# A change to a kernel

A Trainium2 kernel in raw Bass. Each change is traced through the code before it is run; then its result is given, and at the end why.

## The inputs

From the reference program:

~~~python
D_MODEL = 1024
BATCH = 1
SEQ = 1024
DEPTH = 1
DEC_BATCH = 8
DEC_SEQ = 16
PAST_LEN = 256
CHUNK = 64
N_HEADS_A = 16
HEAD_DIM = 64
D_ATT = N_HEADS_A * HEAD_DIM
D_RNN = D_MODEL
N_RNN_BLOCKS = 16
RNN_BLOCK = D_RNN // N_RNN_BLOCKS
CONV_WIDTH = 4
RGLRU_C = 8.0
N_GROUPS = 4
EXPERTS_PER_GROUP = 8
N_EXPERTS = N_GROUPS * EXPERTS_PER_GROUP
TOP_K = 2
D_EXPERT = 512
Q_BLOCK = 128
MOE_BLOCK = 128
FORGET_BIAS_INIT = 2.0
EPS = 1e-6
D_IN = 3 * D_ATT + N_HEADS_A + 2 * D_RNN
SPLITS = [D_ATT, 2 * D_ATT, 3 * D_ATT, 3 * D_ATT + N_HEADS_A, 3 * D_ATT + N_HEADS_A + D_RNN]
kernel_name = 'fox_rglru_hmoe_stream_step'
~~~

The reference program's inputs, by name, type and shape:

~~~text
x_prompt: float32 [1, 1024, 1024]
x_sample: float32 [8, 16, 1024]
cache_k: float32 [1, 8, 256, 16, 64]
cache_v: float32 [1, 8, 256, 16, 64]
cache_logf: float32 [1, 8, 256, 16]
state_conv: float32 [1, 8, 3, 1024]
state_h: float32 [1, 8, 1024]
c_prompt: float32 [1, 1024]
c_sample: float32 [8, 1024]
w_mod: float32 [1, 1024, 6144]
b_mod: float32 [1, 6144]
norm1: float32 [1, 1024]
w_in: float32 [1, 1024, 5136]
b_f: float32 [1, 16]
conv_w: float32 [1, 4, 1024]
conv_b: float32 [1, 1024]
w_r: float32 [1, 16, 64, 64]
b_r: float32 [1, 1024]
w_i: float32 [1, 16, 64, 64]
b_i: float32 [1, 1024]
rglru_lambda: float32 [1, 1024]
w_gate: float32 [1, 1024, 2048]
b_gate: float32 [1, 2048]
w_pa: float32 [1, 1024, 1024]
w_pb: float32 [1, 1024, 1024]
w_out: float32 [1, 1024, 1024]
norm2: float32 [1, 1024]
w_rg: float32 [1, 1024, 4]
b_rg: float32 [1, 4]
w_re: float32 [1, 1024, 32]
b_re: float32 [1, 32]
w1: float32 [1, 32, 1024, 512]
w3: float32 [1, 32, 1024, 512]
w2: float32 [1, 32, 512, 1024]
norm_f: float32 [1024]
~~~

## The kernel

This version passes the check below. Parts that the changes do not touch are left out, as marked.

~~~python
from contextlib import ExitStack
import concourse.bass as bass
from concourse import mybir
from concourse.alu_op_type import AluOpType as ALU
F32 = mybir.dt.float32
I32 = mybir.dt.int32
U32 = mybir.dt.uint32
F32R = mybir.dt.float32r
ACT = mybir.ActivationFunctionType
AX_X = mybir.AxisListType.X
P = 128
D = 1024
CH = D // P
# ... lines 14 to 16 left out
TOK = SEQ + SMP
# ... lines 18 to 21 left out
H, HD = 16, 64
NC_ = DB + 1
G3 = 3
NG = TOK // G3
# ... lines 26 to 35 left out
R_CW, R_CB, R_BR, R_BI, R_LAM, R_BG, R_H0, R_CV = 0, 4, 5, 6, 7, 8, 10, 18
NR = 42
class Steps:
    def __init__(self, eng, sem):
        self.eng, self.sem, self.base, self.n = eng, sem, 0, 0
# ... lines 41 to 47 left out
def trunk(nc, a, o):
    (y_p, y_s, k_p, v_p, lf_p, cv_p, h_p, k_s, v_s, lf_s, cv_s, h_s) = o
    with ExitStack() as ctx:
        sems = {}
        def sem(name):
            if name not in sems:
                sems[name] = nc.alloc_semaphore(name=name)
            return sems[name]
# ... lines 56 to 101 left out
        pT = sb("pT", [P, CH, NR])
# ... lines 103 to 115 left out
        PS = ctx.enter_context(nc.psum_tensor("PS", [P, 8, 512], F32))
# ... lines 117 to 155 left out
        h_place = {what: k for k, what in enumerate(h_order)}
# ... lines 157 to 162 left out
        wvh = [part(f"wv_hi{j}", n, 4096, CH, 512) for j, n in enumerate(("weights", "region4"))]
        wvl = [part(f"wv_lo{j}", n, 0, CH, 512) for j, n in enumerate(("weights", "region4"))]
# ... lines 165 to 184 left out
        mn, ls, rl = small[:, 16:32], small[:, 32:48], small[:, 48:64]
# ... lines 186 to 194 left out
        def cache_in(e, n, rows_, name):
            v, r = cache_at[n], rows_.rearrange("(t p) h d -> p t (h d)", p=P)
            for k in range(2):
                half = r[:, k, :] if len(v.shape) == 3 else r[:, k, :].rearrange("p (x n) -> p x n", x=v.shape[2])
                e.dma_start(v[:, k], half).then_inc(sem(name), 16)
# ... lines 200 to 218 left out
        hrow = qTs[:].rearrange("p c n -> p (c n)")[0:36, :]
# ... lines 220 to 223 left out
        wmh = [part(f"wm_hi{s}", "weights", 2048 * s + 1024, CH, P) for s in range(4)] + [part("wm_hi4", "region4", 2368 + 2 * TOK, CH, P)]
        wml = [part(f"wm_lo{s}", "weights", 2048 * s, CH, P) for s in range(4)] + [kT_lo]
        oa = view(R4, 0, CH, NG)
# ... lines 227 to 229 left out
        sg = [[view(mixtmp, 2 * NG * x + NG * q, NG) for q in range(2)] for x in range(4)]
        tm = [[t.rearrange("p c n -> p (c n)")[:, NG * q:NG * (q + 1)] for q in range(2)] for t in (kTs, qTs[:])]
        LEAD = 3
        XS = G3 * CH
        mix_order = [("gate", x, q) for x in range(LEAD) for q in range(2)]
        for x in range(XS):
            mix_order.append(("ob", x, 1))
            if x + LEAD < XS:
                mix_order += [("gate", x + LEAD, 0), ("gate", x + LEAD, 1)]
            mix_order.append(("oa", x, 0))
        first_slots = (0, 1, 4, 0, 1, 4)
        mix_slot = [first_slots[k] if k < 2 * LEAD else {"ob": 2 * (x in (XS - 3, XS - 1)), "oa": 1 + 2 * (x in (XS - 3, XS - 1)), "gate": 2 + q}[kind] for k, (kind, x, q) in enumerate(mix_order)]
        mix_turn = [mix_slot[:k].count(mix_slot[k]) for k in range(len(mix_order))]
        mix_place = {what: k for k, what in enumerate(mix_order)}
        wo_first = {k: 2 * n for n, k in enumerate(k for k, what in enumerate(mix_order) if what[0] != "gate" and what[1] in (XS - 5, XS - 4))}
# ... lines 245 to 251 stand in the diff
            return whole[:, :, off:off + width]
        wo = [columns(view(R2, 0, CH, TOK), 512 * k, 512) for k in range(2)]
        wol = [columns(hTl, 512 * k, 512) for k in range(2)]
        woh = [columns(obl, 0, 512), part("wo_hi1", "weights", 4096, CH, 512)]
        def pieces(chunk, off, width):
            return view(R1, 0, CH, TOK)[:, chunk:chunk + D // width, off:off + width]
        G1, A2 = ([pieces(4 * k + 2 * q, 0, 512) for k in range(2)] for q in range(2))
# ... lines 259 to 324 left out
        ewl = [part(f"ew_lo{u}", n, UNIT * k, 4, 512) for u, (n, _, k) in enumerate(raw_at)]
        ewh = [part(f"ew_hi{u}", n, UNIT * k, 4, 512) for u, (n, k) in enumerate(hi_at)]
# ... lines 327 to 345 left out
        y01 = [[view(R, D * t, D) for t in range(PT_)] + [view(WR, D * k, D)] for k, R in enumerate((R1, R2))]
# ... lines 347 to 358 left out
        copy, tt, ts, stt = nc.vector.tensor_copy, nc.vector.tensor_tensor, nc.vector.tensor_scalar, nc.vector.scalar_tensor_tensor
        act, mm, tr = nc.scalar.activation, nc.tensor.matmul, nc.tensor.transpose
        def lo_of(eng, lo, x, hi):
            return eng.tensor_tensor(lo, x, hi.bitcast(F32), ALU.subtract)
        def product3(out, lh, ll, rh, rl, ready=None):
            for c in range(CH):
                if ready:
                    ready(c)
# ... lines 367 to 372 stand in the diff
                last = mm(out, lhs(c), rhs(c), start=c == 0, stop=c == CH - 1)
            return last
        with nc.Block() as block:
            @block.sync
            def _(e):
                def rows_in(t):
                    e.dma_start(xt[t], cut(xs if t == PT_ else xp[t * P:(t + 1) * P, :], xt[t])).then_inc(sem(f"x_in{t}"), 16)
# ... lines 380 to 398 left out
                e.dma_start(prow[R_BG:R_BG + 2, :], a["b_gate"].rearrange("a (r d) -> (a r) d", r=2)).then_inc(sem("p_in"), 16)
# ... lines 400 to 453 left out
            def _(e):
# ... lines 455 to 463 left out
                for q in range(4):
                    rows_ = slice(32 * q, 32 * q + 32)
                    e.tensor_copy(fold[rows_, :], ident[rows_, 32 * q:32 * q + NC_]).then_inc(sem("fold"), 1)
# ... lines 467 to 482 left out
            def _(e):
# ... lines 484 to 486 left out
                act(csig, crow, ACT.Sigmoid).then_inc(sem("c_sig"), 1)
                def rms_tile(t):
# ... lines 489 to 493 left out
                    act(rms1[:, t:t + 1], ssq1[:, t:t + 1], ACT.Sqrt, scale=1.0 / D, bias=eps).then_inc(sem("rms"), 1)
                def put_x(t):
                    e.wait_ge(sem("xn_T"), t + 1)
                    act(xT[:, :, t * P:(t + 1) * P], banks(turn_bank[t], 2).rearrange("p (c n) -> p c n", c=CH), ACT.Copy).then_inc(sem("xc_A"), 1)
                def put_h(k):
# ... lines 499 to 503 left out
                    act(hTh[:, c, cols], xT[:, c, cols], ACT.Identity, scale=A1[:, c, 0:1], bias=B1[:, c, 0:1]).then_inc(sem("h_hi"), 1)
                def split_v(n, k):
                    e.wait_ge(sem(f"wv_in{n}{k}"), 16)
                    act(wvh[n][:, 2 * k:2 * k + 2, :], wv[n][:, 2 * k:2 * k + 2, :], ACT.Copy).then_inc(sem("wv_hi"), 1)
                def put_v(q):
                    n, t = divmod(q, NT)
                    e.wait_ge(sem("v_mm"), q + 1)
                    act(vtok[:, t, 512 * n:512 * (n + 1)], PS[:, v_bank(q), :], ACT.Copy).then_inc(sem("v_evA"), 1)
# ... lines 512 to 539 left out
                act(hTh[:, :, SEQ:TOK], h_samp.rearrange("p (c n) -> p c n", c=CH), ACT.Copy).then_inc(sem("h_hi"), 1)
# ... lines 541 to 543 left out
                act(wfh, wf, ACT.Copy).then_inc(sem("wf_hi"), 1)
# ... lines 545 to 548 left out
                for n in range(G3):
                    e.wait_ge(sem("f_mm"), n + 1)
                    act(fz[:, n * NG:(n + 1) * NG], PS[0:H, 4 + n, 0:NG], ACT.Identity, bias=bf[:]).then_inc(sem("fz"), 1)
                e.wait_ge(sem("pT"), 1)
                act(t8[:], pT[:, :, R_LAM], ACT.Abs).then_inc(sem("sp"), 1)
# ... lines 554 to 560 left out
                act(t8[:], t8[:], ACT.Ln, bias=ones[:, 0:1]).then_inc(sem("sp"), 1)
                e.wait_ge(sem("fa"), 2)
                act(fa, fa, ACT.Ln, bias=ones[0:H, 0:1]).then_inc(sem("fa"), 1)
                for q in range(NT + 1, 2 * NT, 2):
                    put_v(q)
                    if q == NT + 3:
                        e.wait_ge(sem("w0_in"), 32)
                        act(wqh, wq, ACT.Copy).then_inc(sem("w0_hi"), 1)
                        e.wait_ge(sem("lf"), 1)
                        act(wkh, wk, ACT.Copy).then_inc(sem("w0_hi"), 1)
                    if q == NT + 5:
                        e.wait_ge(sem("clf_ps"), 1)
                        act(Fs[:, :, 0:PAST], banks(4, 4, H).rearrange("p (b n) -> p b n", b=DB), ACT.Copy).then_inc(sem("Fs_old"), 1)
                for n in range(G3):
                    e.wait_ge(sem("q0_mm"), n + 1)
                    act(qb[0][:, n * NG:(n + 1) * NG], PS[:, 4 + n, 0:NG], ACT.Copy, scale=-(HD ** -0.5)).then_inc(sem("q0_ev"), 1)
                e.wait_ge(sem("wq_in"), 16)
                act(wqh, wq, ACT.Copy).then_inc(sem("qk_hi"), 1)
            @block.vector
            def _(e):
# ... lines 581 to 676 left out
                copy(pT[:].rearrange("p c r -> p (c r)"), PS[:, 7, 0:CH * NR]).then_inc(sem("pT"), 1)
# ... lines 678 to 690 left out
                ts(sp4, pT[:, :, R_LAM], -1.0, 0.0, ALU.mult, ALU.max).then_inc(sem("spd"), 1)
# ... lines 692 to 713 left out
            def _(e):
# ... lines 715 to 817 left out
                for q in range(NT, 2 * NT):
                    v_product(q)
                    if q == NT + 2:
                        e.wait_ge(sem("lf"), 1)
                        e.wait_ge(sem("pT"), 1)
# ... lines 823 to 834 left out
                for g in range(2 * G3):
# ... lines 836 to 841 left out
                    wl, wh = (wkl, wkh) if keys else (wql, wqh)
# ... lines 843 to 856 left out
        def width(g):
# ... lines 858 to 868 left out
        use = ({}, {})
# ... lines 870 to 904 left out
        MOD_SETS = ((0, 4, 1, 0), (4, 8, 1, 0), (8, 12, 1, 1), (12, 16, 7, 1))
# ... lines 906 to 914 left out
        with nc.Block() as block:
            @block.sync
            def _(e):
# ... lines 918 to 1045 left out
                def panel_in(k):
                    kind, x, q = mix_order[k]
                    if mix_turn[k]:
                        e.wait_ge(sem(f"wm_mm{mix_slot[k]}"), mix_turn[k])
                    elif mix_slot[k] < 2:
                        e.wait_ge(sem(("xb_mm", "gb_mm")[mix_slot[k]]), CH * 3)
# ... lines 1052 to 1057 left out
                    e.dma_start(wm[mix_slot[k]], w[:, :, x % CH * P + off:(x % CH + 1) * P + off]).then_inc(sem(f"wm_in{mix_slot[k]}"), 16)
                def group(n):
                    if n:
                        e.wait_ge(*panel_used(mix_place["oa", n * CH - 1, 0]))
# ... lines 1062 to 1065 left out
                    e.dma_start(oa, oa_d.rearrange("(c p) t -> p c t", p=P)[:, :, n * NG:(n + 1) * NG]).then_inc(sem("oa_in"), 16)
# ... lines 1067 to 1069 left out
                for x in range(XS):
# ... lines 1071 to 1090 left out
                    if x == 2 * CH + 4:
                        e.wait_ge(*panel_used(mix_place["ob", 2 * CH - 1, 1]))
                        for j in range(2):
                            e.wait_ge(sem(f"mix_st{j}"), CH // 2 * 16)
                        for j in range(2):
                            e.dma_start(mt[j], mix_tile(j * P)).then_inc(sem(f"mt_first{j}"), 16)
                e.wait_ge(*panel_used(mix_place["gate", XS - 1, 1]))
# ... lines 1098 to 1101 left out
                e.dma_start(mix_d[(CH - 1) * P:CH * P, 2 * NG:3 * NG], tm[1][0]).then_inc(sem("mix_st_last"), 16)
            @block.gpsimd
            def _(e):
# ... lines 1105 to 1148 left out
                def pads(i, j):
                    m = i * 2 + j
                    e.wait_ge(sem(f"conv{j}"), i)
                    e.tensor_copy(xbs[j][:, :, 0:3], pT[:, bass.ds(m, 1), R_CV:NR].rearrange("p a (b k) -> p (a b) k", b=DB)).then_inc(sem(f"xpad{j}"), 1)
# ... lines 1153 to 1169 left out
                def split_m(k):
                    e.wait_ge(sem(f"wm_hi{mix_slot[k]}"), mix_turn[k] + 1)
                    lo_of(e, wml[mix_slot[k]], wm[mix_slot[k]], wmh[mix_slot[k]]).then_inc(sem(f"wm_lo{mix_slot[k]}"), 1)
                split_m(0)
                e.wait_ge(sem(f"wm_in{mix_slot[3]}"), mix_turn[3] * 16 + 16)
                e.tensor_copy(wmh[mix_slot[3]], wm[mix_slot[3]]).then_inc(sem(f"wm_hi{mix_slot[3]}"), 1)
# ... lines 1176 to 1178 left out
                def row_sum(n, i, j):
                    e.wait_ge(sem(f"mixd{j}"), n * CH // 2 + i + 1)
                    e.tensor_tensor(tm[j][0], tm[j][0], tm[j][1], ALU.add).then_inc(sem(f"mixa{j}"), 1)
                    e.reg_mov(count, n * CH // 2 + i + 1)
                    e.wait_ge(sem("hrow"), 1)
                    e.wait_ge(sem(f"mixa{j}"), count)
                    e.dma_start(mix_d[bass.ds(i * 256 + j * P, P), n * NG:(n + 1) * NG], tm[j][0]).then_inc(sem(f"mix_st{j}"), 16)
# ... lines 1186 to 1191 left out
            def _(e):
                count = e.alloc_register("count")
                def split_qk(p, keys):
                    e.wait_ge(sem("wk_in" if keys else "wq_in"), p * 16)
                    act(wkh if keys else wqh, wk if keys else wq, ACT.Copy).then_inc(sem("qk_hi"), 1)
                def put_q(p, n, turn):
# ... lines 1198 to 1200 left out
                    act(qb[p % 2][:, n * NG:(n + 1) * NG], PS[:, 7, 0:NG], ACT.Copy, scale=-(HD ** -0.5)).then_inc(sem("q_ev"), 1)
# ... lines 1202 to 1205 left out
                def exps(g, hh):
                    u, row = 2 * (g % PT_) + hh, probs_of(g, hh)
                    e.wait_ge(sem(f"ttr{hh}"), g + 1)
                    act(row, row, ACT.Exp, scale=-1.0, bias=mn[:, u:u + 1], accum_out=ls[:, u:u + 1]).then_inc(sem(f"exp{hh}"), 1)
                def put_keys_out(p):
# ... lines 1211 to 1213 left out
                    act(kst[:, 4:8, :], PS[:, 5, :].rearrange("p (t n) -> p t n", t=4), ACT.Copy).then_inc(sem("ev1"), 1)
                def put_turned(w, c):
# ... lines 1216 to 1218 left out
                    act(PTb[c][1][:, 0:m], PS[:, 5, 0:m], ACT.Copy).then_inc(sem("ev1"), 1)
                def put_out(g):
# ... lines 1221 to 1225 left out
                    act(ob[s][:, (1 - k % 2) * P:(2 - k % 2) * P], PS[:, 6, (g % 4) * P:(g % 4 + 1) * P], ACT.Copy).then_inc(sem("ot_ev"), 1)
# ... lines 1227 to 1259 left out
                def put_keys(b):
                    e.wait_ge(sem("kc_ps"), 2 * b + 1)
                    act(kcT[b % 2][:, 0:4, 0:PAST], banks(0, 2).rearrange("p (c n) -> p c n", c=4), ACT.Copy).then_inc(sem("kc_A"), 1)
                def exps(b, g):
                    q = 2 * (b % 2) + g
                    e.wait_ge(sem("s_ttr"), 2 * b + g + 1)
                    act(sS[b % 2][:, g, :], sS[b % 2][:, g, :], ACT.Exp, scale=-1.0, bias=mn[:, q:q + 1], accum_out=ls[:, q:q + 1]).then_inc(sem("s_exp"), 1)
                def put_probs(b, g):
                    e.wait_ge(sem("s_tp"), 2 * b + g + 1)
                    act(PTs[b % 2][:, g, :, :], PS[:, 6, 0:3 * P].rearrange("p (k n) -> p k n", k=3), ACT.Copy).then_inc(sem("s_ptA"), 1)
                def put_values(b):
                    e.wait_ge(sem("spv"), b + 1)
                    act(osb[b % 2].rearrange("p g n -> p (g n)"), PS[:, 7, 0:256], ACT.Copy).then_inc(sem("o_ev"), 1)
                def put_o(b):
                    e.wait_ge(sem("ot2_mm"), b + 1)
                    act(oas[0:HD, :, b * DS:(b + 1) * DS], PS[0:HD, 7, 256:512].rearrange("p (c n) -> p c n", c=CH)[:, :, 0:DS], ACT.Copy).then_inc(sem("so_A"), 1)
# ... lines 1276 to 1305 left out
                def split_x(k, m):
                    e.wait_ge(sem(f"wx_in{k}"), m * 16 + 16)
                    act(wxh[k], wx[k], ACT.Copy).then_inc(sem(f"wx_hi{k}"), 1)
# ... lines 1309 to 1312 left out
                def gates(i, j, after_sigmoids):
                    m = i * 2 + j
                    e.wait_ge(sem("scan"), m)
                    for n in range(G3):
# ... lines 1317 to 1320 left out
                        cols = slice(n * NG, (n + 1) * NG)
                        act(rr[:, cols], PS[:, b, 0:NG], ACT.Sigmoid, bias=pT[:, bass.ds(m, 1), R_BR]).then_inc(sem("sig"), 1)
                        act(ii[:, cols], PS[:, b + 1, 0:NG], ACT.Sigmoid, bias=pT[:, bass.ds(m, 1), R_BI]).then_inc(sem("sig"), 1)
# ... lines 1324 to 1334 left out
                def split_m(k):
                    e.wait_ge(sem(f"wm_in{mix_slot[k]}"), mix_turn[k] * 16 + 16)
                    act(wmh[mix_slot[k]], wm[mix_slot[k]], ACT.Copy).then_inc(sem(f"wm_hi{mix_slot[k]}"), 1)
                def step(new, old, more=True):
                    if new:
# ... lines 1340 to 1343 left out
                        for n in range(G3):
                            e.wait_ge(sem("xb_mm"), m * 3 + n + 1)
                            if n < 2:
                                act(xbuf[j][:, 3 + n * NG:3 + (n + 1) * NG], PS[:, n, 0:NG], ACT.Copy).then_inc(sem(f"xb_ev{j}"), 1)
                            else:
                                act(xbuf[j][:, 3 + n * NG:3 + SEQ], PS[:, n, 0:SEQ - n * NG], ACT.Copy).then_inc(sem(f"xb_ev{j}"), 1)
                                act(xbs[j][:, :, 3:3 + DS], PS[:, n, SEQ - n * NG:NG].rearrange("p (b t) -> p b t", b=DB), ACT.Copy).then_inc(sem(f"xb_ev{j}"), 1)
                    def next_weights():
                        if new and more:
                            split_x(0, m + 1)
                        elif new:
# ... lines 1355 to 1363 left out
                            act(gel[j][:, n * NG:(n + 1) * NG], PS[:, 3 + n, 0:NG], ACT.Gelu_apprx_tanh).then_inc(sem(f"gb_ev{j}"), 1)
                        if more:
                            split_x(1, m + 1)
                e.wait_ge(sem("bw_zero2"), 2)
                step((0, 0), None)
                with e.Fori(0, CH // 2 - 1) as i:
                    step((i, 1), (i, 0))
                    step((i + 1, 0), (i, 1))
# ... lines 1372 to 1381 stand in the diff
                        e.wait_ge(sem("ri_mm"), 2 * (CH - 1) + n + 1)
                    else:
                        e.wait_ge(sem("ri_done1"), CH // 2)
                    cols = slice(n * NG, (n + 1) * NG)
                    act(rr[:, cols], PS[:, b, 0:NG], ACT.Sigmoid, bias=pT[:, CH - 1, R_BR:R_BR + 1]).then_inc(sem("sig"), 1)
                    act(ii[:, cols], PS[:, b + 1, 0:NG], ACT.Sigmoid, bias=pT[:, CH - 1, R_BI:R_BI + 1]).then_inc(sem("sig"), 1)
                def split_oa(n):
                    e.wait_ge(sem("oa_in"), n * 16 + 16)
                    if n == 0:
                        e.wait_ge(sem("wm_mm4"), 2)
                    for c in range(0, CH, 2):
                        act(oah[:, c:c + 2, :], oa[:, c:c + 2, :], ACT.Copy).then_inc(sem("oa_hi"), 1)
                def split_ob(n):
                    if n:
                        e.wait_ge(*panel_used(mix_place["ob", n * CH - 1, 1]))
# ... lines 1397 to 1399 left out
                    for c in range(0, CH, 2):
                        act(obh[:, c:c + 2, :], obT[:, c:c + 2, n * NG:(n + 1) * NG], ACT.Copy).then_inc(sem("ob_hi"), 1)
# ... lines 1402 to 1411 left out
                for k in range(3):
                    put_gate(k)
                split_m(5)
                split_ob(0)
                put_gate(3)
                split_m(6)
                put_gate(4)
                e.wait_ge(sem("oas_st"), 16)
                e.wait_ge(sem("hc_ps"), 1)
                act(hrow, banks(6, 2, 36), ACT.Copy).then_inc(sem("hrow"), 1)
                e.wait_ge(sem("hrow"), 1)
                e.dma_start(h_p[0], hrow[0:1, :]).then_inc(sem("hc_out"), 16)
                e.dma_start(h_s[0], hrow[1:9, :]).then_inc(sem("hc_out"), 16)
                e.dma_start(cv_p[0, 0], hrow[9:12, :]).then_inc(sem("hc_out"), 16)
                e.dma_start(cv_s[0].rearrange("b k d -> (b k) d"), hrow[12:36, :]).then_inc(sem("hc_out"), 16)
                split_m(7)
                put_gate(5)
                for k in range(2 * LEAD, len(mix_order)):
                    kind, x, q = mix_order[k]
                    if (kind, q) == ("gate", 0) and x % CH == LEAD - 1:
# ... lines 1432 to 1439 stand in the diff
                        c = wo_first[k]
                        if c == 0:
                            e.wait_ge(sem("wo0_in"), 64)
                            e.wait_ge(*panel_used(mix_place["ob", 2 * CH - 1, 1]))
                        act(woh[0][:, c:c + 2, :], wo[0][:, c:c + 2, :], ACT.Copy).then_inc(sem("wo0_hi"), 1)
                    if k in mt_first:
                        j = mt_first[k]
                        e.wait_ge(sem(f"mt_first{j}"), 16)
                        e.wait_ge(*panel_used(mix_place["gate", XS - 1, 1]))
                        act(mth[j], mt[j], ACT.Copy).then_inc(sem("mt_first_hi"), 1)
                e.wait_ge(sem("hc_out"), 64)
            @block.vector
            def _(e):
# ... lines 1453 to 1472 left out
                def scores(g, hh):
                    p, r = step_of(g)
                    u, n = 2 * (g % PT_) + hh, width(g)
# ... lines 1476 to 1480 left out
                def norm(g, hh):
# ... lines 1482 to 1484 left out
                    nc.vector.reciprocal(rl[:, u:u + 1], ls[:, u:u + 1]).then_inc(sem("recip"), 1)
                    e.wait_ge(sem("recip"), recips[0])
                    ts(row, row, rl[:, u:u + 1], None, ALU.mult).then_inc(sem(f"norm{hh}"), 1)
# ... lines 1488 to 1500 left out
                def put_mod(n):
                    _, u1, bank, k = MOD_SETS[n]
# ... lines 1503 to 1506 left out
                    tt(mrow[k], PS[:, bank, :], mrow[k], ALU.add).then_inc(sem("modv_row"), 1)
# ... lines 1508 to 1515 left out
                for w in range(NS):
# ... lines 1517 to 1519 left out
                    for n, g in enumerate(ahead):
# ... lines 1521 to 1565 left out
                def norm(b, g):
                    q = 2 * (b % 2) + g
                    e.wait_ge(sem("s_exp"), 2 * b + g + 1)
                    nc.vector.reciprocal(rl[:, q:q + 1], ls[:, q:q + 1]).then_inc(sem("s_rl"), 1)
                    e.wait_ge(sem("s_rl"), 2 * b + g + 1)
                    ts(sS[b % 2][:, g, :], sS[b % 2][:, g, :], rl[:, q:q + 1], None, ALU.mult).then_inc(sem("s_pn"), 1)
# ... lines 1572 to 1594 left out
                def conv(i, j):
# ... lines 1596 to 1598 left out
                    par = lambda r: pT[:, bass.ds(m, 1), r]
                    xcs = xc[j][:, SEQ:TOK].rearrange("p (b t) -> p b t", b=DB)
                    for k in range(4):
                        if k:
                            st.wait()
                        for dst, src in ((xc[j][:, 0:SEQ], xbuf[j][:, k:k + SEQ]), (xcs, xbs[j][:, :, k:k + DS])):
                            if k == 0:
                                st.did(ts(dst, src, par(R_CW), par(R_CB), ALU.mult, ALU.add))
                            elif k < 3 or dst is not xcs:
# ... lines 1608 to 1611 left out
                def recur(i, j):
# ... lines 1613 to 1623 left out
                    st.did(tt(t8[:], a0, pT[:, bass.ds(m, 1), R_H0:R_H0 + DB].rearrange("p a b -> p (a b)"), ALU.mult))
# ... lines 1625 to 1644 left out
                    recur(i, 1)
                st.base, st.n = (CH // 2 - 1) * PER + CONV, 0
                conv(CH // 2 - 1, 1)
                recur(CH // 2 - 1, 0)
                def split_m(k):
                    e.wait_ge(sem(f"wm_hi{mix_slot[k]}"), mix_turn[k] + 1)
                    lo_of(nc.vector, wml[mix_slot[k]], wm[mix_slot[k]], wmh[mix_slot[k]]).then_inc(sem(f"wm_lo{mix_slot[k]}"), 1)
# ... lines 1652 to 1667 stand in the diff
                        lo_of(nc.vector, oal[:, c:c + 2, :], oa[:, c:c + 2, :], oah[:, c:c + 2, :]).then_inc(sem("oa_lo"), 1)
                def split_ob(n):
                    cols = slice(n * NG, (n + 1) * NG)
                    for c in range(0, CH, 2):
                        e.wait_ge(sem("ob_hi"), n * 4 + c // 2 + 1)
                        lo_of(nc.vector, obl[:, c:c + 2, cols], obT[:, c:c + 2, cols], obh[:, c:c + 2, :]).then_inc(sem("ob_lo"), 1)
                e.wait_ge(sem("y_made0"), CH // 2)
                for k in (1, 2):
                    e.wait_ge(sem(f"wm_in{mix_slot[k]}"), mix_turn[k] * 16 + 16)
                    copy(wmh[mix_slot[k]], wm[mix_slot[k]]).then_inc(sem(f"wm_hi{mix_slot[k]}"), 1)
                    split_m(k)
                recur(CH // 2 - 1, 1)
                split_ob(0)
                split_m(6)
                split_m(7)
                for k in range(2 * LEAD, len(mix_order)):
                    kind, x, q = mix_order[k]
                    if (kind, q) == ("gate", 0) and x % CH == LEAD - 1:
# ... lines 1686 to 1691 stand in the diff
                        split_oa(x // CH)
                    if k in wo_first:
                        c = wo_first[k]
                        e.wait_ge(sem("wo0_hi"), c // 2 + 1)
                        lo_of(nc.vector, wol[0][:, c:c + 2, :], wo[0][:, c:c + 2, :], woh[0][:, c:c + 2, :]).then_inc(sem("wo0_lo"), 1)
                    if k in mt_first:
                        e.wait_ge(sem("mt_first_hi"), mt_first[k] + 1)
                        lo_of(nc.vector, mtl[mt_first[k]], mt[mt_first[k]], mth[mt_first[k]]).then_inc(sem("mt_first_lo"), 1)
                e.wait_ge(sem("mixp"), XS)
                e.wait_ge(sem("mixd1"), XS // 2)
                tt(tm[1][0], tm[1][0], tm[1][1], ALU.add).then_inc(sem("mix_last"), 1)
            @block.tensor
            def _(e):
                def scores(w):
# ... lines 1706 to 1714 left out
                    for g in tiles(w):
                        r, n = step_of(g)[1], width(g)
                        for c0 in range(0, n, 512):
                            c1 = min(n, c0 + 512)
                            for hh in range(2):
                                rows_ = slice(hh * HD, (hh + 1) * HD)
                                if g and g == first and c0 == 0:
                                    e.wait_ge(sem(f"ttr{hh}"), g)
                                last = mm(banks(2 * hh, 2)[:, off_s[g] + c0:off_s[g] + c1], qb[j][rows_, r * P:(r + 1) * P], kb[j][rows_, c0:c1], start=True, stop=True)
# ... lines 1724 to 1743 left out
                def values(w):
                    p = pair_of(w)[0]
                    for c, (g, b0, b1) in enumerate(parts(w)):
# ... lines 1747 to 1751 left out
                        for b in range(b0, b1):
                            for hh in range(2):
                                last = mm(PS[hh * HD:(hh + 1) * HD, 6, (g % 4) * P:(g % 4 + 1) * P], vtok[:, b, p * P + hh * HD:p * P + (hh + 1) * HD],
# ... lines 1755 to 1757 left out
                def project(first, n):
                    for k in range(first, first + n):
# ... lines 1760 to 1767 left out
                        wl, wh = (wkl, wkh) if keys else (wql, wqh)
                        cols = slice(q * NG, (q + 1) * NG)
                        mm(PS[:, 7, 0:NG], wh[:, c, :], hTl[:, c, cols], start=c == 0, stop=False)
                        mm(PS[:, 7, 0:NG], wl[:, c, :], hTh[:, c, cols], start=False, stop=False)
                        last = mm(PS[:, 7, 0:NG], wh[:, c, :], hTh[:, c, cols], start=False, stop=c == CH - 1)
# ... lines 1773 to 1775 left out
                def modulate(w, where):
                    for u in mod_at.get((w, where), ()):
                        u0, u1, bank, _ = next(x for x in MOD_SETS if u < x[1])
                        if u == u0 and bank == 7:
                            e.wait_ge(sem("q_ev"), (CH - 1) * G3)
                        elif u == u0:
                            e.wait_ge(sem("ttr0"), tiles(w + 1)[0])
                        e.wait_ge(sem(mod_in(u)[0]), mod_in(u)[1])
                        for q in range(4):
                            out, w_ = PS[32 * q:32 * q + 32, bank, :], {15: view(WR, 2048, 4, 512)}.get(u, mod_v[u % 2])[:, q, :]
                            if u == 14:
                                out, w_ = out.rearrange("p (x n) -> p x n", x=2), vtok[:, 2 * q:2 * q + 2, 512:768]
                            last = mm(out, cT[:, u % CH, :], w_, start=u == u0, stop=u == u1 - 1)
# ... lines 1789 to 1828 left out
                def sample_scores(b):
# ... lines 1830 to 1832 left out
                    for g in range(2):
                        if b:
                            e.wait_ge(sem("s_ttr"), 2 * b + g - 1)
                        for q in range(4):
                            last = mm(PS[32 * q:32 * q + 32, 4 + g, 0:LK], qbd[b % 2][:, 4 * g + q, :], kcT[b % 2][:, 4 * g + q, :], start=True, stop=True)
# ... lines 1838 to 1845 left out
                def sample_products(b):
# ... lines 1847 to 1851 left out
                    for g in range(2):
                        e.wait_ge(sem("s_ptA"), 2 * b + g + 1)
                        for k in range(2):
                            for q in range(4):
                                c, qs = 4 * g + q, slice(q * 32, q * 32 + 32)
                                mm(PS[qs, 7, g * P:(g + 1) * P], PTs[b % 2][:, g, k, qs], cached(value_place[b % 4], k, c), start=k == 0, stop=False)
                        for q in range(4):
                            c, qs = 4 * g + q, slice(q * 32, q * 32 + 32)
                            last = mm(PS[qs, 7, g * P:(g + 1) * P], PTs[b % 2][0:DS, g, 2, qs], v16[b % 2][:, c * P:(c + 1) * P], start=False, stop=True)
# ... lines 1861 to 1880 left out
                def gates(i, j, n):
# ... lines 1882 to 1888 left out
                    for k in range(2):
                        last = mm(PS[:, b + k, 0:NG], bw[j][:, k, :], xc[j][:, n * NG:(n + 1) * NG], start=True, stop=True)
                    last.then_inc(sem(f"ri_done{j}") if n == G3 - 1 else sem("ri_mm"), 1)
                def step(new, old):
# ... lines 1893 to 1895 left out
                    def project(k, n):
                        cols = slice(n * NG, (n + 1) * NG)
                        product3(PS[:, 3 * k + n, 0:NG], lambda c: wxh[k][:, c, :], lambda c: wxl[k][:, c, :],
# ... lines 1899 to 1921 left out
                e.wait_ge(sem("so_D"), DB)
                step((0, 0), None)
                with e.Fori(0, CH // 2 - 1) as i:
                    step((i, 1), (i, 0))
                    step((i + 1, 0), (i, 1))
                step((CH // 2 - 1, 1), (CH // 2 - 1, 0))
                def panel(k):
# ... lines 1929 to 1952 stand in the diff
                gates(CH // 2 - 1, 1, 2)
                for k in range(1, 2 * LEAD - 1):
                    panel(k)
                e.wait_ge(sem("h_cp"), 2 * CH)
                for jj in range(2):
                    e.wait_ge(sem(f"tails{jj}"), CH)
                for c in range(CH):
                    last = tr(PS[0:36, 6 + c // 4, (c % 4) * P:(c % 4 + 1) * P], hc[:, c, :], ident[:])
                last.then_inc(sem("hc_ps"), 1)
                for k in range(2 * LEAD - 1, len(mix_order)):
                    panel(k)
                e.wait_ge(sem("sg"), 2 * XS)
                for _k in range(20):
                    mm(PS[:, 2, 0:P], ident[:], ident[:], start=True, stop=True)
        clear_semaphores("mix_st0", "mix_st_last", "wo1_in")
        with nc.Block() as block:
            @block.sync
            def _(e):
# ... lines 1971 to 1999 left out
                load_units(slice(0, 1), 0, (0, 1))
# ... lines 2001 to 2004 left out
                load_units(slice(0, 1), 0, (2, 3))
# ... lines 2006 to 2009 left out
                for s in range(NE):
                    if s + 1 < NE:
                        load_units(slice(s + 1, s + 2), s + 1, range(4))
                    load_units(slice(s, s + 1), s, (4, 5))
# ... lines 2014 to 2093 left out
                    e.wait_ge(sem("both"), t + 1)
# ... lines 2095 to 2099 left out
            def _(e):
                def split_mt(j, n):
                    e.wait_ge(sem(f"mt{j}"), n * 16)
                    act(mth[j], mt[j], ACT.Copy).then_inc(sem(f"mt_hi{j}"), 1)
                e.wait_ge(sem("wo1_in"), 16)
                for c in range(0, CH, 2):
                    act(woh[1][:, c:c + 2, :], wo[1][:, c:c + 2, :], ACT.Copy).then_inc(sem("wo_hi"), 1)
                def rms2(t):
# ... lines 2108 to 2113 left out
                    act(rms[:, j:j + 1], ssq[:, j:j + 1], ACT.Sqrt, scale=1.0 / D, bias=eps).then_inc(sem(f"rms2{j}"), 1)
# ... lines 2115 to 2124 left out
                def put_h2(t):
# ... lines 2126 to 2129 left out
                    if t == LAST:
                        act(h2T[j][:, 0:4, :], PS[:, 4, :].rearrange("p (c n) -> p c n", c=4), ACT.Copy).then_inc(sem(f"ht_D{j}"), 1)
                        e.wait_ge(sem(f"ht_mm{j}"), n + 2)
                    act(h2T[j][:, 4:8, :], PS[:, 5, :].rearrange("p (c n) -> p c n", c=4), ACT.Copy).then_inc(sem(f"ht_A{j}"), 1)
# ... lines 2134 to 2144 left out
                act(rms[:, 0:1], ssq[:, 0:1], ACT.Sqrt, scale=1.0 / D, bias=bias_b).then_inc(sem("rms20"), 1)
                send(LAST)
                put_h2(LAST)
                def split(u, s):
# ... lines 2149 to 2152 left out
                    act(ewh[w], ew[w], ACT.Copy).then_inc(sem(f"eu_hi{w}"), 1)
                def first_x(k):
                    e.wait_ge(sem("tx_mm" if k else "tx_half"), 1)
                    act(xTh[:, 4 * k:4 * k + 4, :], PS[:, k, :].rearrange("p (c n) -> p c n", c=4), ACT.Copy).then_inc(sem("xT_A" if k else "xT_Ah"), 1)
                def put_x(s):
                    e.wait_ge(sem("tx_mm"), s + 1)
                    act(xTh, banks(0, 2).rearrange("p (c n) -> p c n", c=CH), ACT.Copy).then_inc(sem("xT_A"), 1)
# ... lines 2160 to 2165 left out
                def put_h(s):
                    e.wait_ge(sem("eh_T"), s + 1)
                    act(hidden_at(s)[0], PS[:, 4, :].rearrange("p (c n) -> p c n", c=DE // P), ACT.Copy).then_inc(sem("hhT_A"), 1)
                def put_y(s, k):
# ... lines 2170 to 2176 left out
                    act(yo[j][:, 512 * k:512 * (k + 1)], PS[:, 5 + k, :], ACT.Copy).then_inc(sem("yo_A"), 1)
# ... lines 2178 to 2226 left out
                def first(t):
                    if t:
                        e.wait_ge(sem("both"), t)
                    e.wait_ge(sem(f"y0_in{t}"), 16)
                    act(first_ps, y01[0][t], ACT.Copy, scale=wts[:, 0, t:t + 1]).then_inc(sem("y0w"), 1)
# ... lines 2232 to 2237 left out
                def root(t):
                    j = t % RING
                    e.wait_ge(sem("ss3"), t + 1)
                    act(rms3s[:, j:j + 1], ssq3[:, j:j + 1], ACT.Sqrt, scale=1.0 / D, bias=eps).then_inc(sem("rms3"), 1)
                first(0)
                act(bias_b, wts[:, 0, 0:1], ACT.Sqrt).then_inc(sem("ready"), 1)
# ... lines 2244 to 2506 left out
                    stt(out=acc[j], in0=y01[1][t], scalar=wts[:, 1, t:t + 1], in1=first_ps, op0=ALU.mult, op1=ALU.add).then_inc(sem("both"), 1)
# ... lines 2508 to 2514 left out
                    e.wait_ge(sem("both"), NT)
# ... lines 2516 to 2525 left out
            def _(e):
# ... lines 2527 to 2529 left out
                def half(j, k, first=False, chunks=range(CH)):
# ... lines 2531 to 2561 left out
                def rank(t):
# ... lines 2563 to 2569 left out
                    mm(ranks_of(t), upper[:], M[:, t % 2, :], start=t == 0, stop=True).then_inc(sem("rank_mm"), 1)
# ... lines 2571 to 2576 left out
                def total():
                    e.wait_ge(sem("table"), 3)
                    e.wait_ge(sem("Mrun"), NT)
                    mm(PS[:, 7, 0:NE], ones[:], Mrun[:, NT % 2, :], start=True, stop=True).then_inc(sem("total_mm"), 1)
# ... lines 2581 to 2586 left out
                for t in range(2, LAST):
# ... lines 2588 to 2594 left out
                    half(j, 1).then_inc(sem(f"out_mm{j}"), 1)
# ... lines 2596 to 2599 left out
                half(0, 0).then_inc(sem("out_h0"), 1)
# ... lines 2601 to 2604 left out
                half(0, 1, chunks=range(6, CH)).then_inc(sem("out_mm0"), 1)
# ... lines 2606 to 2729 left out
~~~

## The check

Each version is built for the chip and then run in the instruction-level simulator with its race detector on. The run must end, and the outputs must be finite and agree with the reference within bounds. A version can fail by a data race, a semaphore race, a deadlock, NaN or inf, wrong values, a read of memory that it has not written, or a refusal by the build. The simulator fills memory that was never written with NaN and refuses most reads of bytes that still belong to an earlier tile. The race detector takes semaphore waits and drains, with what follows from them, as order. Queue order serves between TensorE's matmuls and transposes, except in the row-tile case below; on another engine it does not order a compute instruction's write after an earlier compute instruction's read, whatever the distance. It also counts as data races, when nothing orders them, two engines on one PSUM bank and 32-partition quadrant, reads included; two matmuls from different row tiles of one tiling mode into one bank and quadrant; and two Pool instructions in which different Q7 cores both read or both write the same 16 partitions, the cores being counted from each operand's start partition. A wait on an engine's compute instruction covers its earlier compute instructions. Most reads of SBUF or PSUM bytes last written under another tensor's name are refused, padding included.

## Change 1, to the kernel above

~~~diff
--- before.py
+++ after.py
@@ -245,7 +245,14 @@
         mt_first = {k: n for n, k in enumerate(k for k, what in enumerate(mix_order) if what[1] == XS - 2 and what[0] != "gate")}
         def panel_bank(k):
             kind, x, q = mix_order[k]
-            return (2 + 2 * (x % 2) + q) if kind == "gate" else (0, 6)[x % 2] + q
+            if kind == "gate":
+                return 2 + 2 * (x % 2) + q if x < LEAD else 2 + 2 * q
+            return 0 if q else 6
+        def panel_place(k):
+            kind, x, q = mix_order[k]
+            return sg[x % 4][q] if kind == "gate" else tm[x % 2][q]
+        def halves_of(k):
+            return k + 1 - 2 * LEAD
         def panel_used(k):
             return sem(f"wm_mm{mix_slot[k]}"), mix_turn[k] + 1
         def columns(whole, off, width=P):
@@ -367,6 +374,14 @@
                 mm(out, lh(c), rl(c), start=c == 0, stop=False)
                 mm(out, ll(c), rh(c), start=False, stop=False)
                 last = mm(out, lh(c), rh(c), start=False, stop=c == CH - 1)
+            return last
+        def product3_rows(bank, width, lh, ll, rh, rl, ready):
+            for c in range(CH):
+                ready(c)
+                for k, (l, r) in enumerate(((lh, rl), (ll, rh), (lh, rh))):
+                    for half in range(2):
+                        rows_ = slice(64 * half, 64 * half + 64)
+                        last = mm(PS[:, bank + half, 0:width], l(c)[rows_], r(c)[rows_], start=c == 0 and k == 0, stop=c == CH - 1 and k == 2)
             return last
         def product(out, lhs, rhs):
             for c in range(CH):
@@ -1372,10 +1387,28 @@
                 step((CH // 2 - 1, 1), (CH // 2 - 1, 0), False)
                 def put_gate(k):
                     _, x, q = mix_order[k]
+                    if x < LEAD:
+                        e.wait_ge(*panel_used(k))
+                        logit = PS[:, panel_bank(k), 0:NG]
+                    else:
+                        e.wait_ge(sem("sum"), halves_of(k))
+                        logit = sg[x % 4][q]
+                    act(sg[x % 4][q], logit, ACT.Sigmoid, bias=pT[:, x % CH, R_BG + q:R_BG + q + 1]).then_inc(sem("sg"), 1)
+                def first_half(k):
+                    kind, x, q = mix_order[k]
+                    j = x % 2
+                    if kind == "gate":
+                        if x >= 4:
+                            e.wait_ge(sem(f"mixd{j}"), x // 2 - 1)
+                    elif q:
+                        if x >= 2:
+                            e.wait_ge(sem(f"mix_st{j}"), x // 2 * 16)
+                        elif j:
+                            e.wait_ge(sem("hc_out"), 64)
+                        else:
+                            e.wait_ge(sem("wm_mm4"), 2)
                     e.wait_ge(*panel_used(k))
-                    if x >= 4:
-                        e.wait_ge(sem(f"mixd{x % 2}"), x // 2 - 1)
-                    act(sg[x % 4][q], PS[:, panel_bank(k), 0:NG], ACT.Sigmoid, bias=pT[:, x % CH, R_BG + q:R_BG + q + 1]).then_inc(sem("sg"), 1)
+                    act(panel_place(k), PS[:, panel_bank(k), 0:NG], ACT.Copy).then_inc(sem("half"), 1)
                 def last_gates(n):
                     b = (6, 0, 6)[n]
                     if n < 2:
@@ -1432,8 +1465,9 @@
                         split_ob(x // CH)
                     if k + 2 < len(mix_order):
                         split_m(k + 2)
-                    if kind == "gate":
-                        put_gate(k)
+                    first_half(k)
+                    if mix_order[k - 1][0] == "gate":
+                        put_gate(k - 1)
                     if (kind, q) == ("gate", 0) and x % CH == LEAD:
                         split_oa(x // CH)
                     if k in wo_first:
@@ -1652,16 +1686,12 @@
                 def gated(k):
                     _, x, q = mix_order[k]
                     j = x % 2
-                    if q:
-                        if x >= 2:
-                            e.wait_ge(sem(f"mix_st{j}"), x // 2 * 16)
-                        elif j:
-                            e.wait_ge(sem("hc_out"), 64)
-                        else:
-                            e.wait_ge(sem("wm_mm4"), 2)
                     e.wait_ge(sem("sg"), 2 * x + q + 1)
-                    e.wait_ge(*panel_used(k))
-                    tt(tm[j][q], PS[:, panel_bank(k), 0:NG], sg[x % 4][q], ALU.mult).then_inc(sem("mixp" if q else f"mixd{j}"), 1)
+                    e.wait_ge(sem("sum"), halves_of(k))
+                    tt(tm[j][q], tm[j][q], sg[x % 4][q], ALU.mult).then_inc(sem("mixp" if q else f"mixd{j}"), 1)
+                def halves(k):
+                    e.wait_ge(sem("half"), halves_of(k))
+                    tt(panel_place(k), PS[:, panel_bank(k) + 1, 0:NG], panel_place(k), ALU.add).then_inc(sem("sum"), 1)
                 def split_oa(n):
                     for c in range(0, CH, 2):
                         e.wait_ge(sem("oa_hi"), n * 4 + c // 2 + 1)
@@ -1686,6 +1716,7 @@
                         split_ob(x // CH)
                     if k + 2 < len(mix_order):
                         split_m(k + 2)
+                    halves(k)
                     if kind != "gate":
                         gated(k)
                     if (kind, q) == ("gate", 0) and x % CH == LEAD:
@@ -1929,24 +1960,32 @@
                     kind, x, q = mix_order[k]
                     n = x // CH
                     e.wait_ge(sem(f"wm_lo{mix_slot[k]}"), mix_turn[k] + 1)
-                    if kind == "gate" and x >= 2:
+                    if kind == "gate" and x > LEAD:
+                        e.wait_ge(sem("sum"), halves_of(mix_place["gate", x - 1, q]))
+                    elif kind == "gate" and x == LEAD:
+                        e.wait_ge(sem("sg"), 4 if q else 6)
+                    elif kind == "gate" and x >= 2:
                         e.wait_ge(sem("sg"), 2 * (x - 2) + q + 1)
                     elif kind == "gate":
                         e.wait_ge(sem("xb_ev1"), 4 * (CH // 2))
                         e.wait_ge(sem("gb_ev1"), G3 * (CH // 2))
-                    elif x >= 2:
-                        e.wait_ge(sem("mixp"), x - 1) if q else e.wait_ge(sem(f"mixd{x % 2}"), x // 2)
                     elif x:
-                        e.wait_ge(sem("hrow"), 1)
+                        e.wait_ge(sem("sum"), halves_of(mix_place[kind, x - 1, q]))
                     else:
                         e.wait_ge(sem("sig"), 6 * CH)
+                        if kind == "oa":
+                            e.wait_ge(sem("hrow"), 1)
                     def ready(c):
                         if kind != "gate" and c % 2 == 0:
                             e.wait_ge(sem(kind + "_lo"), n * 4 + c // 2 + 1)
                     cols = slice(n * NG, (n + 1) * NG)
                     xh, xl = {"gate": (hTh[:, :, cols], hTl[:, :, cols]), "oa": (oah, oal), "ob": (obh, obl[:, :, cols])}[kind]
-                    product3(PS[:, panel_bank(k), 0:NG], lambda c: wmh[mix_slot[k]][:, c, :], lambda c: wml[mix_slot[k]][:, c, :],
-                             lambda c: xh[:, c, :], lambda c: xl[:, c, :], ready).then_inc(panel_used(k)[0], 1)
+                    wh, wl = wmh[mix_slot[k]], wml[mix_slot[k]]
+                    if k < 2 * LEAD:
+                        last = product3(PS[:, panel_bank(k), 0:NG], lambda c: wh[:, c, :], lambda c: wl[:, c, :], lambda c: xh[:, c, :], lambda c: xl[:, c, :])
+                    else:
+                        last = product3_rows(panel_bank(k), NG, lambda c: wh[:, c, :], lambda c: wl[:, c, :], lambda c: xh[:, c, :], lambda c: xl[:, c, :], ready)
+                    last.then_inc(panel_used(k)[0], 1)
                 gates(CH // 2 - 1, 1, 0)
                 gates(CH // 2 - 1, 1, 1)
                 panel(0)
~~~

### Trace

1. Hunks in order.
 - `panel_bank`: gates with x < LEAD keep 2 + 2*(x%2) + q. Later gates get 2 + 2*q, `ob` gets 0, `oa` gets 6, each meaning a pair. `panel_place` and `halves_of(k) = k - 5` are new.
 - `product3_rows`: two 64-row matmuls per term, into `bank` and `bank + 1`.
 - ScalarE: `put_gate` takes its logit from PSUM (x < LEAD) or from `sg` after `sum`. `first_half` copies the first bank and increments `half`.
 - ScalarE loop: `first_half(k)`, then `put_gate(k - 1)` if the previous entry is a gate.
 - VectorE: `gated` reads `tm` and `sg`. `halves` adds the second bank and increments `sum`. The `mix_st`, `hc_out` and `wm_mm4` waits move to ScalarE.
 - VectorE loop: `halves(k)` before `gated(k)`.
 - TensorE `panel`: new bank waits, and `product3_rows` for k >= 6.

2. Order of entries, by hand: k = 0..5 are gates (0,0), (0,1), (1,0), (1,1), (2,0), (2,1). Then 6 = ob0, 7 = gate(3,0), 8 = gate(3,1), 9 = oa0, 10 = ob1, 11 and 12 = gate 4, 13 = oa1, 14 = ob2, 18 = ob3. The last are ob23 and oa23. `half` and `sum` rise by one per k from 6, so `halves_of(6)` = 1 and the count is consistent on both engines.

3. Is `product3_rows` legal? Operands are `l(c)[rows_]` and `r(c)[rows_]`, both starting at partition 0 or 64, K = 64, M = 128, N = NG = 1152/3 = 384 fp32, taking TOK as 1024 + 128; this fits one 512-column bank. The start flag falls on k == 0 of c == 0 for each half, stop on the last of each. The PSUM page of the Trainium skill makes different row tiles in one bank a collision; here half 0 writes `bank` and half 1 `bank + 1`. Each bank sees one row tile within a panel, so that closes.

4. Are banks safe from panel to panel? `ob` x waits `sum` of ob x-1, and that sum waits `half`, so both readers of 0 and 1 are done. `oa` is the same for 6 and 7. A gate with x > 3 waits `sum` of the gate before it with equal q, covering 2,3 or 4,5. ob0 waits `sig` >= 48, which covers the last sigmoids on 0,1 and 6,7. oa0 adds `hrow` >= 1 for the transposes copied out of 6 and 7. These hold.

5. What about x == LEAD? gate(3,1) writes 4 and 5, read before by sigmoids 3 and 4; `sg` >= 4 is right. gate(3,0) writes 2 and 3, read by the sigmoids of gate(2,0) (bank 2) and gate(2,1) (bank 3). It waits `sg` >= 6, the sixth sigmoid. That is right only if no later ScalarE instruction reads bank 3.

6. Does one? ScalarE's code before the loop is `split_m(7)` then `put_gate(5)`, unchanged. This gives `sg` = 6. The loop begins at `range(2 * LEAD, ...)`, k = 6: `split_m(8)`, `first_half(6)`, then `if mix_order[k - 1][0] == "gate": put_gate(k - 1)`. `mix_order[5]` is gate (2,1). So `put_gate(5)` is issued again. With x = 2 < LEAD it takes the PSUM branch: it waits `panel_used(5)`, long met, and reads `PS[:, 3, 0:NG]` a second time into `sg[2][1]`, making `sg` = 7.

7. Is that second read ordered with TensorE panel 7? ScalarE reaches it after `first_half(6)`, which waits for panel 6 to finish. On TensorE, panel 7 follows panel 6. Its waits are `wm_lo` for slot of k = 7, whose high part is ScalarE's `split_m(7)` and whose low part is VectorE's `split_m(7)`, both before the loops, and `sg` >= 6, met by the first `put_gate(5)`. `ready` waits for nothing when kind is "gate". So as panel 6 ends, TensorE starts writing banks 2 and 3 while ScalarE copies bank 0 and then reads bank 3. No semaphore stands between the second read and the write of the upper half of gate(3,0).

8. Consequences of that overlap. The accesses are a TensorE write and a ScalarE read of one bank in all four quadrants; the PSUM page calls this `PSUM_COLLISION`, and the check counts it as a race. If the write gets in, `sg[2][1]` also takes the sigmoid of a partial gate(3,0) product, and ob2's rows come out wrong. Opposite order would leave the same value, but order is still unproved.

9. Does the extra increment damage later `sg` waits? From then on sigmoid (x,q) gives 2x + q + 2, so `gated` can pass one sigmoid early. ob3 (k = 18) waits `sg` >= 8, now met by gate(3,0). However `halves(18)` waits `half` >= 13, and `first_half(18)` follows the sigmoid of gate(3,1) on ScalarE, whose completion that wait covers. So no second race comes from this. The closing `sg` >= 2*XS = 48 is met by gate(23,0), which itself waited for the `sum` of that gate; the warm-up matmuls on bank 2 are behind its readers.

10. Can the loops lock? ScalarE at k waits `sum` of k-1. VectorE produces it in iteration k-1 after `split_m(k + 1)`, whose high part ScalarE issued at k-1, and after `half` of k-1. `split_oa(0)` at k = 7 is issued on ScalarE without needing a later VectorE sum. ob x >= 2 waits `mix_st` of x-2, whose oa is four entries or more earlier (ob2 at 14, oa0 at 9). gate 4 waits `mixd0` >= 1 from k = 9. No cycle appears.

11. Moved waits: `tm[j][1]` is now first written by `first_half`, which carries `mix_st`, `hc_out` >= 64 or `wm_mm4` >= 2. `tm[j][0]` follows at oa, later on the same engine and behind the same wait. `sg[x % 4]` reuse is held by `mixd` >= x//2 - 1. `halves` has one PSUM input and one SBUF input, which is legal.

12. Weighing. The one fault is the repeated `put_gate(5)` at k = 6, whose bank 3 read has no order against gate(3,0)'s matmuls. The missing order is in the code on every schedule; wrong values depend on timing and come second. A data race report is the forecast.

Verdict before the run: it fails with a data race (chance of passing: 4 in 100).

### Result

The version failed with a data race.

~~~text
PsumBankConflict: PSUM bank conflict (core 0): Activation READ(PS) and the earlier PE WRITE(PS) both use PSUM bank 3, partitions 0-31, and nothing orders them: the earlier instruction is PE instruction #5158 and engine Activation is only synchronized with PE instructions through #5146.
Prior Instruction I-11721 :  PE Matmult out=[dt.float32@PS_set+1536:[[4096, 128], [1, 384]]] in=[dt.float32r@h_hi_49_set+590976:[[9216, 64], [1, 384]], dt.float32r@wm_hi2_68_set+65664:[[1024, 64], [1, 128]]] start_tensor_calc=False stop_tensor_calc=False tile_size=(64, 128) tile_position=(64, 0) 
Current Instruction I-3950 : ACT Activation wait:S[wm_mm4]>=2 out=[dt.float32@mixtmp_set+1920:[[3072, 128], [1, 384]]] in=[dt.float32@PS_set+1536:[[4096, 128], [1, 384]], dt.float32@pT_set+93:[[336, 128], [1, 1]], 1, 0] func=ActivationFunctionType.Sigmoid  update:S[sg]++1
~~~

## Trying a fix

Step 6 found it: Activation I-3950 is the repeated `put_gate(5)`, waiting `wm_mm4` >= 2 and reading bank 3; PE I-11721 (#5158), a (64, 0) row tile, is gate(3,0)'s upper half. The loop must skip k = 6; the guard keeps the ordered earlier call.

~~~diff
--- before.py
+++ after.py
@@ -1467,5 +1467,5 @@
                         split_m(k + 2)
                     first_half(k)
-                    if mix_order[k - 1][0] == "gate":
+                    if k > 2 * LEAD and mix_order[k - 1][0] == "gate":
                         put_gate(k - 1)
                     if (kind, q) == ("gate", 0) and x % CH == LEAD:
~~~

Each gate is now sigmoided once, so the sixth `sg` follows the only sigmoid on bank 3 and panel 7 waits for it. Later `sg` counts return to 2x + q + 1, and the total is 48, as the final wait expects. No wait or tile is added. What remains is a hidden fault in left-out lines, such as a reused semaphore name, or a value bound met differently by the split sums. Chance of passing: 85 in 100.

The patched version passed the check.

The pass confirms that the repeated `put_gate(5)` was the fault. The guard cures it, adds no order and gives up no part of the change; deleting the call before the loop looks equally possible, but was not run. The forecast's "the only sigmoid on bank 3" is false: gate (0,1) is read from bank 3 as well, as the second sigmoid. The patched version was not run on a chip.

## Why change 1 failed

The deciding rule is in the PSUM page of the Trainium skill and in the stated check: two engines on one bank and quadrant need an order. Before the change the loop handled entry k itself, so each gate ran once. On a chip an overlap gives `PSUM_COLLISION` and mostly wrong read data, and a late read would put a partial product's sigmoid in `sg[2][1]` (not run).

The trace in hindsight. Steps 6 and 7 decided it: the repeated call and its missing order against panel 7. Step 10 has one false count: "whose oa is four entries or more earlier". After the gates run out the order is ob21, oa21, ob22, oa22, ob23, oa23, so oa20 is three entries before ob22, and oa21 three before ob23; the absence of a cycle still stands, as that oa is earlier. Its "ScalarE at k waits `sum` of k-1" is also too wide: that wait is made only where entry k - 1 is a gate with x >= LEAD. Step 3 took TOK as 1152 with one term left out; the message's 384 columns confirm NG. The extra `sg` increment of step 9 is absent from the patched version. Its pass settles, in the check, the doubts over row tiles, the other bank handovers and deadlock.

To carry over. When a loop is changed to handle the previous entry (k - 1), run its first trip against the prologue: an entry already handled there is done twice, and a wait counted on the first does not cover the second.
